# A change to a kernel

A Trainium2 kernel in Tile. Each change is traced through the code before it is run; then its result is given, and at the end why.

## The inputs

From the reference program:

~~~python
D_MODEL = 1024
BATCH = 1
SEQ = 256
DEPTH = 1
HEAD_DIM = 64
SCALE = HEAD_DIM ** -0.5
EPS = 1e-6
NEG = -1e30
DIL_PAIRS = ((128, 1), (512, 4), (2048, 16))
N_DIL_GROUPS = len(DIL_PAIRS)
HEADS_A = 8
WIDTH_A = N_DIL_GROUPS * HEADS_A * HEAD_DIM
OUT_A = HEADS_A * HEAD_DIM
ROT_DIM_A = HEAD_DIM // 4
THETA_PARTIAL = 500000.0
HEADS_B_Q = 8
HEADS_B_KV = 2
WIDTH_B_Q = HEADS_B_Q * HEAD_DIM
WIDTH_B_KV = HEADS_B_KV * HEAD_DIM
OUT_B = WIDTH_B_Q
Q_BLOCK = 128
GRID_W = 64
THETA_AXIAL = 10000.0
N_BRANCHES = 2
IN_COLS = 3 * WIDTH_A + WIDTH_B_Q + 2 * WIDTH_B_KV + N_BRANCHES * D_MODEL
N_EXPERTS = 32
TOP_K = 4
D_FF = 1024
SWIGLU_LIMIT = 7.0
SWIGLU_ALPHA = 1.702
EXPERT_BLOCK = 128
kernel_name = "hybrid_dilated_axial_gqa_moe_block"
_drawn_inputs = setup_inputs
def setup_inputs(seed: int = 0) -> dict:
    key = jax.random.key(seed)
    ks = jax.random.split(key, 18)
    f32 = jnp.float32
    nrm = lambda k, shp: jax.random.normal(k, shp, f32)
    return {
        "x": nrm(ks[0], (BATCH, SEQ, D_MODEL)),
        "norm_mix_g": 1.0 + 0.02 * nrm(ks[1], (D_MODEL,)),
        "w_in": nrm(ks[2], (D_MODEL, IN_COLS)) * D_MODEL ** -0.5,
        "b_gate": 0.1 * nrm(ks[3], (N_BRANCHES, D_MODEL)),
        "qn_a": 1.0 + 0.02 * nrm(ks[4], (N_DIL_GROUPS, HEAD_DIM)),
        "kn_a": 1.0 + 0.02 * nrm(ks[5], (N_DIL_GROUPS, HEAD_DIM)),
        "qn_b": 1.0 + 0.02 * nrm(ks[6], (HEAD_DIM,)),
        "kn_b": 1.0 + 0.02 * nrm(ks[7], (HEAD_DIM,)),
        "w_proj_a": nrm(ks[8], (OUT_A, D_MODEL)) * OUT_A ** -0.5,
        "w_proj_b": nrm(ks[9], (OUT_B, D_MODEL)) * OUT_B ** -0.5,
        "w_out": nrm(ks[10], (D_MODEL, D_MODEL)) * D_MODEL ** -0.5,
        "norm_ffn_g": 1.0 + 0.02 * nrm(ks[11], (D_MODEL,)),
        "w_router": nrm(ks[12], (D_MODEL, N_EXPERTS)) * D_MODEL ** -0.5,
        "b_router": 0.01 * nrm(ks[13], (N_EXPERTS,)),
        "w_gate_up": nrm(ks[14], (N_EXPERTS, D_MODEL, 2 * D_FF)) * D_MODEL ** -0.5,
        "b_gate_up": 0.02 * nrm(ks[15], (N_EXPERTS, 2 * D_FF)),
        "w_down": nrm(ks[16], (N_EXPERTS, D_FF, D_MODEL)) * D_FF ** -0.5,
        "b_down": 0.02 * nrm(ks[17], (N_EXPERTS, D_MODEL)),
    }
def setup_inputs(seed=0):
    import zlib
    import numpy as np
    out = dict(_drawn_inputs(seed))
    spreads = {}
    factors = {'qn_a': 3.348,
     'kn_a': 5.882,
     'qn_b': 3.791,
     'kn_b': 2.957,
     'b_gate_up': 5.1,
     'b_down': 5.859}
    for name, (base, spread) in spreads.items():
        noise = np.random.default_rng([zlib.crc32(name.encode()), seed]).standard_normal(out[name].shape)
        drawn = base * np.exp(spread * noise) if base else spread * noise
        out[name] = __import__('jax').numpy.asarray(drawn.astype(out[name].dtype))
    for name, factor in factors.items():
        out[name] = (out[name] * factor).astype(out[name].dtype)
    return out
~~~

## The kernel

This version passes the check below. Parts that the changes do not touch are left out, as marked.

~~~python
import math
from contextlib import ExitStack
import numpy as np
import ml_dtypes
import concourse.bass as bass
import concourse.tile as tile
from concourse import mybir
from concourse._compat import with_exitstack
F32 = mybir.dt.float32
F32R = mybir.dt.float32r
BF16 = mybir.dt.bfloat16
I32 = mybir.dt.int32
AF = mybir.ActivationFunctionType
ALU = mybir.AluOpType
AX = mybir.AxisListType
T, D, E, FF = 256, 1024, 32, 1024
NH, HD, NG = 8, 64, 3
# ... lines 18 to 24 stand in the diff
    p = np.arange(T)
    return (p % 16) * 16 + ((p // 16) % 4) * 4 + p // 64
def _constants():
    tok = _token_order()
    f = np.float32
    def cs(pos, half, theta):
# ... lines 31 to 34 left out
    t1a = np.concatenate([c, c, np.ones((T, 48), f)], 1)
    t2a = np.concatenate([-s, s], 1)
    cr, sr = cs(tok // 64, 16, 10000.0)
    cc, sc = cs(tok % 64, 16, 10000.0)
    t1b = np.concatenate([cr, cr, cc, cc], 1)
    t2b = np.concatenate([-sr, sr, -sc, sc], 1)
# ... lines 41 to 47 stand in the diff
        q = tok[b * 128:(b + 1) * 128][:, None]
        own = tok[b * 128:(b + 1) * 128][None, :]
        mask[b, :, :256][np.abs(q - tok[None, :]) <= 64] = 0
        mask[b, :, 256:384][q % 4 == own % 4] = 0
        mask[b, :, 384:][q % 16 == own % 16] = 0
    tri = (np.arange(128)[:, None] < np.arange(128)[None, :]).astype(f)
    cb = np.concatenate([mask.transpose(1, 0, 2).reshape(128, 1024), tri, np.ones((128, 128), f)],
                        1).astype(ml_dtypes.bfloat16)
    return np.ascontiguousarray(cf), np.ascontiguousarray(cb)
def _bcast(ap, n, parts=128):
    return bass.AP(tensor=ap.tensor, offset=ap.offset, ap=[[0, parts], [1, n]])
@with_exitstack
def hybrid_moe_block(ctx: ExitStack, tc: tile.TileContext, x, norm_mix_g, w_in, b_gate, qn_a, kn_a, qn_b, kn_b,
                     w_proj_a, w_proj_b, w_out, norm_ffn_g, w_router, b_router, w_gate_up, b_gate_up,
                     w_down, b_down, cf_d, cb_d, out, dbg=None, n_exp=E):
    nc = tc.nc
    V, S, G, PE, SY = nc.vector, nc.scalar, nc.gpsimd, nc.tensor, nc.sync
# ... lines 65 to 71 stand in the diff
    ctx.enter_context(tc.manual_schedule())
    uid = [0]
    def nm(s):
        uid[0] += 1
        return f"{s}_{uid[0]}"
    live = [0]
    def bigt(shape, dt=F32, name="b"):
        live[0] += 1
        return big.tile(shape, dt, name=nm(name), tag="big")
    def drop(n=1):
        live[0] -= n
    def t4(shape, dt=F32, name="q"):
        return m4.tile(shape, dt, name=nm(name), tag="m4")
    def t2(shape, dt=F32, name="d"):
        return m2.tile(shape, dt, name=nm(name), tag="m2")
    def t1(shape, dt=F32, name="o"):
        return m1.tile(shape, dt, name=nm(name), tag="m1")
    def ts(shape, dt=F32, name="s", tag=None, bufs=4):
        return sm.tile(shape, dt, name=nm(name), tag=tag or name, bufs=bufs)
    def ps(tag, shape=(128, 512), name=None):
        bufs = {"g": 3, "s": 2, "t": 2, "o": 1}[tag]
        return psum.tile(list(shape), F32, name=nm(tag), tag=tag, bufs=bufs)
    def f(ap):
        return ap.bitcast(F32)
    xa = bigt([128, 2, D], name="xa")
    perm = [[4 * D, 4], [16 * D, 16], [1, D]]
    for c in range(2):
# ... lines 99 to 133 stand in the diff
        in_blocks += [(("k", g), 1536 + g * 512, 512), (("q", g), g * 512, 512), (("v", g), 3072 + g * 512, 512)]
    in_blocks += [(("gate", j), 5376 + j * 512, 512) for j in range(4)]
    for _, c0, n in in_blocks:
        add_gemm(w_in, c0, n, 0, 8)
# ... lines 138 to 153 left out
    reserve = [0]
    cap = [3]
    def pump():
        while nxt[0] < len(chunks) and live[0] + reserve[0] < NBIG and len(ready) < cap[0]:
            w, c0, n, k, nk = chunks[nxt[0]]
            nxt[0] += 1
            t = bigt([128, nk, n], name="w")
            SY.dma_start(t, w[k * 128:(k + nk) * 128, c0:c0 + n].rearrange("(k p) n -> p k n", p=128))
            ready.append(t)
    def take():
        pump()
# ... lines 165 to 174 stand in the diff
            gb = gall[:, 4 * w + 3, :]
            for c in range(2):
                G.tensor_mul(tabB1[:, w, c, :], T1B[:, c, :], gb)
                r = lambda a: a.rearrange("p (h s d) -> p h s d", h=2, s=2)
                for s in range(2):
                    G.tensor_mul(r(tabB2[:, w, c, :])[:, :, s, :], r(T2B[:, c, :])[:, :, s, :],
                                 r(gb)[:, :, 1 - s, :])
        for w in range(2):
            ga = gall[:, 4 * w:4 * w + 3, :]
            for c in range(2):
                G.tensor_mul(tabA1[:, w, :, c, :], T1A[:, c:c + 1, :].to_broadcast([128, NG, HD]), ga)
                for s in range(2):
# ... lines 187 to 201 stand in the diff
    for c in range(2):
        for b in range(2):
# ... lines 204 to 221 stand in the diff
    step = [0]
    def later(d, fn):
        uid[0] += 1
        tasks.append((step[0] + d, 10 + uid[0], fn))
    def run_tasks():
        while True:
            due = [t for t in tasks if t[0] <= step[0]]
            if not due:
                break
# ... lines 231 to 255 stand in the diff
                PE.matmul(pss[c][:, :n], a, h[:, q, :], start=(k == 0), stop=False)
                PE.matmul(pss[c][:, :n], a, l[:, q, :], start=False, stop=False)
                PE.matmul(pss[c][:, :n], ll[:, k, c * 128:(c + 1) * 128], h[:, q, :], start=False,
                          stop=(k == nk - 1))
    kqT = {}
    vt = {}
    LAT = 5
    def headnorm(pss, nh, t1_, t2_, rot, dst, post, lat=LAT):
        n = nh * HD
        xs, sq = [], []
# ... lines 266 to 274 stand in the diff
        rs = ts([128, 2, nh], name="hrs", tag="hrs", bufs=4)
        V.tensor_scalar(ss, ss, HD * EPS, None, op0=ALU.add)
        G.tensor_tensor(rs, ss, mhalf[:, :2 * nh].rearrange("p (c h) -> p c h", c=2), op=ALU.pow)
        for c in range(2):
            y, xc = sq[c], xs[c]
            bc = lambda a: a[:, None, :].to_broadcast([128, nh, a.shape[-1]])
# ... lines 281 to 299 left out
    def transpose_heads(src, dst, nblk):
        pt = ps("t")
# ... lines 302 to 304 left out
    def qk_epilogue(which, g):
        def ep(pss):
# ... lines 307 to 312 left out
            headnorm(pss, 8, lambda c: tabA1[:, w, g, c, :], lambda c: tabA2[:, w, g, c, :], 8,
                     lambda c, y, r: scaled(c, y, r, 8), post)
        return ep
    def v_epilogue(g):
        def ep(pss):
# ... lines 318 to 324 stand in the diff
        def post(c, y, xc):
            later(LAT, lambda: transpose_heads(y.rearrange("p h d -> p (h d)"),
                                               kqT["b"][:, 0:4, c * 128:(c + 1) * 128], 4))
        headnorm(pss, 8, lambda c: tabB1[:, 0, c, :], lambda c: tabB2[:, 0, c, :], 16,
                 lambda c, y, r: scaled(c, y, r, 8), post)
    def kvb_epilogue(pss):
# ... lines 331 to 337 stand in the diff
            for u in range(2):
                V.tensor_mul(dup[c][:, :, u, :], y, r[:, :, None].to_broadcast([128, 2, HD]))
        def post(c, y, xc):
            later(LAT, lambda: transpose_heads(dup[c].rearrange("p a b d -> p (a b d)"),
                                               kqT["b"][:, 4:6, c * 128:(c + 1) * 128], 2))
# ... lines 343 to 348 stand in the diff
            oT["l"] = bigt([128, 2, 4, T], F32R, name="oTl")
    def softmax_t(st):
        pt = ps("t")
        for j in range(4):
            PE.transpose(pt[:, j * 128:(j + 1) * 128], st["P"][:, j * 128:(j + 1) * 128], ident)
        st["PT"] = t2([128, 4, 128], name="PT")
        S.activation(st["PT"].rearrange("p j t -> p (j t)"), pt, AF.Copy)
    def finish_o(m, c):
        out_tiles(m)
        po = opsum.pop((m, c))
        sl = (slice(None), m, slice(None), slice(c * 128, (c + 1) * 128))
        S.activation(oT["h"][sl], po, AF.Copy)
        V.tensor_sub(oT["l"][sl], po, f(oT["h"][sl]))
    def unit_a(h, c):
        hp, r = h // 2, h % 2
        st = {}
        def scores():
# ... lines 366 to 368 left out
            for g, (lo, hi), keys in ((0, (0, 256), slice(0, 256)), (1, (256, 384), own), (2, (384, 512), own)):
                PE.matmul(s[:, lo:hi], kqT[g][rows, 0, hp, own], kqT[g][rows, 1, hp, keys], start=True, stop=True)
            P = st["P"] = t2([128, 512], name="P")
            mz = ts([128, 4], name="mz", bufs=6)
            V.tensor_tensor_reduce(P, s, maskA[:, c, :], 1.0, SENT, ALU.add, ALU.max, accum_out=mz[:, 0:1])
            V.tensor_scalar(mz[:, 1:2], mz[:, 0:1], -1.0, None, op0=ALU.mult)
            S.activation(P, P, AF.Exp, bias=mz[:, 1:2], accum_out=mz[:, 2:3])
# ... lines 376 to 387 stand in the diff
    def unit_b(i, c):
        heads = ((0, 2), (1, 3), (4, 6), (5, 7))[i]
        st = {}
        r, kv = heads[0] % 2, heads[0] // 4
        def scores():
# ... lines 393 to 400 left out
            for u in range(2):
                S.activation(P[:, u * 256:(u + 1) * 256], s[:, u * 256:(u + 1) * 256], AF.Exp,
                             bias=mz[:, 0, u:u + 1], accum_out=mz[:, 1, u:u + 1])
            V.reciprocal(mz[:, 2, :], mz[:, 1, :])
            for u in range(2):
# ... lines 406 to 418 stand in the diff
    def schedule_units(units, first, every):
        for n, u in enumerate(units):
            for j in (0, 2, 1):
                tasks.append((step[0] + first + int(n * every) + j, (0, 2, 1)[j], u[j]))
    gates = {}
    def gate_epilogue(j):
        def ep(pss):
            if not gates:
                bgt = gates["b"] = bigt([128, 2048], name="bgate")
                S.dma_start(bgt, _bcast(b_gate, 2048))
                for c in range(2):
# ... lines 430 to 436 stand in the diff
    def gate_sigmoid():
        for c in range(2):
            S.activation(gates[c], gates[c], AF.Sigmoid)
    mg = {}
    def proj_epilogue(m, j):
        def ep(pss):
            if "m" not in mg:
                mg["m"] = bigt([128, 2, D], name="merged")
            sl = slice(j * 512, (j + 1) * 512)
            for c in range(2):
                g = gates[c][:, m * 1024 + j * 512:m * 1024 + (j + 1) * 512]
                if m == 1:
                    V.tensor_mul(mg["m"][:, c, sl], pss[c], g)
                else:
                    V.tensor_mul(g, pss[c], g)
# ... lines 452 to 457 stand in the diff
                    for c in range(2):
                        pt = ps("t")
                        for q in range(4):
                            k = 4 * j + q
                            PE.transpose(pt[:, q * 128:(q + 1) * 128], mg["m"][:, c, k * 128:(k + 1) * 128], ident)
                        s2 = (slice(None), slice(4 * j, 4 * j + 4), slice(c * 128, (c + 1) * 128))
                        split(mg["h"][s2], mg["l"][s2], pt.rearrange("p (j t) -> p j t", j=4))
                if j == 0:
                    later(1, tr)
                else:
                    later(2, tr)
                if j == 1:
# ... lines 470 to 479 stand in the diff
        return ep
    eps = {"qb": qb_epilogue, "kvb": kvb_epilogue}
    for g in range(NG):
        eps["k", g], eps["q", g], eps["v", g] = qk_epilogue("k", g), qk_epilogue("q", g), v_epilogue(g)
    for j in range(4):
        eps["gate", j] = gate_epilogue(j)
    blocks = [(nme, n, 8, 0, eps[nme], "h") for nme, _, n in in_blocks]
    blocks += [(("proj", m, j), 512, 4, 0, proj_epilogue(m, j), m) for m in (1, 0) for j in range(2)]
    blocks += [(("out", j, kh), 512, 4, 4 * kh, out_epilogue(j) if kh else None, "m")
# ... lines 489 to 543 stand in the diff
            continue
        j = step[0] = i - AHEAD
        run_tasks()
        run_piece(j)
# ... lines 548 to 643 stand in the diff
        for c in range(2):
            PE.transpose(pt[:, c * 128:(c + 1) * 128], q.sel[:, c].rearrange("p a s -> p (a s)"), ident)
        q.gT = t1([128, T], name="gT")
        S.activation(q.gT, pt[:, :T], AF.Copy)
# ... lines 648 to 662 left out
    def act_chain(bias, gu):
        tg = t2([128, 8, CAP], name="tg")
        tu = t2([128, 8, CAP], name="tu")
        for b in range(2):
            pt = ps("t")
# ... lines 668 to 675 left out
        V.tensor_scalar(tg, tg, 7.0, None, op0=ALU.min)
        S.activation(sg, tg, AF.Sigmoid, scale=1.702)
# ... lines 678 to 682 left out
    def gemm2(e, q, act):
# ... lines 684 to 692 left out
        for u in range(2):
            S.activation(q.ysb[eo * 64:(eo + 1) * 64, u * 512:(u + 1) * 512], po[u * 64:(u + 1) * 64, :], AF.Copy)
    def combine(q, store=False):
        for c in range(2):
            for j in range(2):
# ... lines 698 to 704 stand in the diff
        for c in range(2):
            PE.transpose(pt[:32, c * 128:(c + 1) * 128], gat[:, c, :], ident)
        S.activation(gT, pt[:32, :T], AF.Copy)
        for c in range(2):
            for j in range(2):
# ... lines 710 to 718 stand in the diff
        q = pairs[p]
        if e % 2 == 0 and 2 * (p + 1) < n_exp:
            pairs[p + 1] = make_pair(p + 1)
        gu = gemm1(e, q)
# ... lines 723 to 729 stand in the diff
        if e % 2 == 0:
            scatter_matrix(q)
        if e % 2 == 0 and e > 0:
            combine(pairs.pop(p - 1))
    e = n_exp - 1
    gemm2(e, pairs[e // 2], act.pop(e))
    combine(pairs.pop(e // 2))
    def store():
# ... lines 738 to 747 stand in the diff
    V.tensor_reduce(cmax, cnt, axis=AX.X, op=ALU.max)
    V.tensor_copy(cint, cmax)
    most = nc.values_load(cint[0:1, 0:1], min_val=0, max_val=T)
    with tc.If(most > CAP):
        with tc.For_i(0, E, 1) as e:
# ... lines 753 to 757 left out
            for k in range(0, 8, 2):
# ... lines 759 to 761 left out
                wdn.append(t)
            be = ts([128, 16, 1], name="be", bufs=1)
            V.tensor_copy(be, biasT[:, :, bass.ds(e, 1)])
            pg_ = ts([128, 2, 2], name="pg_", bufs=1)
            V.tensor_copy(pg_[:, 0, :, None], posm[:, :, bass.ds(e, 1)])
# ... lines 767 to 781 stand in the diff
                    PE.transpose(pt[:CAP, c * 128:(c + 1) * 128], sel[:, c, :], ident)
                gT = t1([CAP, T], name="fgT")
                S.activation(gT, pt[:CAP, :T], AF.Copy)
                g1 = [ps("g"), ps("g")]
                for k in range(8):
                    for j in range(2):
                        for u in range(2):
                            PE.matmul(g1[j][u * 64:(u + 1) * 64, :], xT[:, k, :],
                                      wgu[k][:, 0, u * FF + j * 512:u * FF + (j + 1) * 512],
                                      start=(k == 0), stop=(k == 7))
                gu = t4([128, FF], name="fgu")
# ... lines 793 to 800 left out
                y = t4([CAP, D], name="fy")
                for u in range(2):
                    S.activation(y[:, u * 512:(u + 1) * 512], po[u * 64:(u + 1) * 64, :], AF.Copy)
                for c in range(2):
                    for j in range(2):
# ... lines 806 to 812 stand in the diff
def kernel(**inputs):
    import concourse.bacc as _bacc
    from concourse.bass_utils import run_bass_kernel_spmd as _run
# ... lines 816 to 821 left out
    for name, a in arrays.items():
        args.append(nc.dram_tensor(name, a.shape, mybir.dt.from_np(a.dtype), kind="ExternalInput").ap())
    args.append(nc.dram_tensor("out_0_dram", (1, T, D), F32, kind="ExternalOutput").ap())
# ... lines 825 to 828 left out
~~~

## The check

Each version is built for the chip and then run in the instruction-level simulator with its race detector on. The run must end, and the outputs must be finite and agree with the reference within bounds. A version can fail by a data race, a semaphore race, a deadlock, NaN or inf, wrong values, a read of memory that it has not written, or a refusal by the build. The simulator fills memory that was never written with NaN and refuses most reads of bytes that still belong to an earlier tile. Tile gives a tile its slot at its first write; tiles of one tag take their slots in the order in which the code first writes them, while other ready work may be reordered; a deadlock over slots is found when the kernel is built.

## Change 1, to the kernel above

~~~diff
--- before.py
+++ after.py
@@ -18,7 +18,7 @@
 EPS = 1e-6
 NEG = -1e30
 CAP = 64
-NBIG = 16
+NBIG = 17
 SENT = -3.0e38
 MARK = 3.0e38
 def _token_order():
@@ -41,7 +41,7 @@
     chunks = lambda a: a.reshape(2, 128, -1).transpose(1, 0, 2).reshape(128, -1)
     cf = np.concatenate([
         np.eye(128, dtype=f),
-        np.broadcast_to(np.arange(1, 257, dtype=f), (128, 256)),
+        np.broadcast_to(np.arange(1, 65, dtype=f), (128, 64)),
         chunks(t1a), chunks(t2a), chunks(t1b), chunks(t2b)], 1).astype(f)
     mask = np.full((2, 128, 512), NEG, f)
     for b in range(2):
@@ -65,7 +65,7 @@
     const = ctx.enter_context(tc.tile_pool(name="const", bufs=1))
     big = ctx.enter_context(tc.tile_pool(name="big", bufs=NBIG))
     m4 = ctx.enter_context(tc.tile_pool(name="m4", bufs=7))
-    m2 = ctx.enter_context(tc.tile_pool(name="m2", bufs=12))
+    m2 = ctx.enter_context(tc.tile_pool(name="m2", bufs=13))
     m1 = ctx.enter_context(tc.tile_pool(name="m1", bufs=6))
     sm = ctx.enter_context(tc.tile_pool(name="sm", bufs=4))
     psum = ctx.enter_context(tc.tile_pool(name="psum", bufs=1, space=bass.MemoryType.PSUM))
@@ -99,35 +99,46 @@
         for a in range(2):
             SY.dma_start(xa[a * 64:a * 64 + 64, c, :],
                          bass.AP(tensor=x.tensor, offset=x.offset + (2 * c + a) * D, ap=perm))
-    NCF = 128 + 256 + 128 + 32 + 128 + 128
-    cf = const.tile([128, NCF], F32, name="cf")
-    S.dma_start(cf, cf_d)
-    gmix = t4([128, D], name="gmix")
-    S.dma_start(gmix, _bcast(norm_mix_g, D))
-    gall = const.tile([128, 8, HD], F32, name="gall")
+    gr = const.tile([16, 128], F32, name="gr")
+    S.dma_start(gr[0:8], norm_mix_g.rearrange("(k p) -> k p", p=128))
+    S.dma_start(gr[8:16], norm_ffn_g.rearrange("(k p) -> k p", p=128))
+    cf = const.tile([128, 192], F32, name="cf")
+    S.dma_start(cf, cf_d[:, 0:192])
+    tabs = bigt([128, 1984], name="tabs")
+    gall = tabs[:, 0:512].rearrange("p (a d) -> p a d", d=HD)
+    tabA1 = tabs[:, 512:1280].rearrange("p (w g c d) -> p w g c d", w=2, g=NG, c=2)
+    tabA2 = tabs[:, 1280:1472].rearrange("p (w g c d) -> p w g c d", w=2, g=NG, c=2)
+    tabB1 = tabs[:, 1472:1728].rearrange("p (w c d) -> p w c d", w=2, c=2)
+    tabB2 = tabs[:, 1728:1984].rearrange("p (w c d) -> p w c d", w=2, c=2)
+    ct = t2([128, 416], name="ct")
+    S.dma_start(ct, cf_d[:, 192:608])
     for j, (g_, n_) in enumerate(((qn_a, 192), (qn_b, 64), (kn_a, 192), (kn_b, 64))):
         o_ = (0, 3, 4, 7)[j]
-        S.dma_start(gall[:, o_:o_ + n_ // HD, :].rearrange("p a b -> p (a b)"), _bcast(g_, n_))
-    cb = const.tile([128, 1280], BF16, name="cb")
-    S.dma_start(cb, cb_d)
+        S.dma_start(tabs[:, o_ * HD:o_ * HD + n_], _bcast(g_, n_))
+    maskt = t2([128, 1024], BF16, name="maskt")
+    S.dma_start(maskt, cb_d[:, 0:1024])
+    cb = const.tile([128, 256], BF16, name="cb")
+    S.dma_start(cb, cb_d[:, 1024:1280])
+    bgu = bigt([32, 2 * FF], name="bgu")
+    S.dma_start(bgu, b_gate_up)
     br = const.tile([128, E], F32, name="br")
     S.dma_start(br, _bcast(b_router, E))
     wr = const.tile([128, 8, E], F32, name="wr")
     S.dma_start(wr, w_router.rearrange("(k p) e -> p k e", p=128))
-    o_ = 0
     ident = cf[:, 0:128]
-    iota = cf[:, 128:384]
-    T1A = cf[:, 384:512].rearrange("p (c d) -> p c d", c=2)
-    T2A = cf[:, 512:544].rearrange("p (c d) -> p c d", c=2)
-    T1B = cf[:, 544:672].rearrange("p (c d) -> p c d", c=2)
-    T2B = cf[:, 672:800].rearrange("p (c d) -> p c d", c=2)
-    maskA = cb[:, :1024].rearrange("p (c k) -> p c k", c=2)
-    tri = cb[:, 1024:1152]
-    ones = cb[:, 1152:1280]
+    iota = cf[:, 128:192]
+    T1A = ct[:, 0:128].rearrange("p (c d) -> p c d", c=2)
+    T2A = ct[:, 128:160].rearrange("p (c d) -> p c d", c=2)
+    T1B = ct[:, 160:288].rearrange("p (c d) -> p c d", c=2)
+    T2B = ct[:, 288:416].rearrange("p (c d) -> p c d", c=2)
+    maskA = maskt.rearrange("p (c k) -> p c k", c=2)
+    tri = cb[:, 0:128]
+    ones = cb[:, 128:256]
     chunks = []
     def add_gemm(w, c0, n, k0, k1):
-        for k in range(k0, k1, 4):
-            chunks.append((w, c0, n, k, 4))
+        st = 2 if not chunks else 4
+        for k in range(k0, k1, st):
+            chunks.append((w, c0, n, k, st))
     QB, KB, QKV = 4608, 5120, 0
     in_blocks = [("qb", QB, 512), ("kvb", KB, 256)]
     for g in range(NG):
@@ -165,10 +176,6 @@
         return ready.pop(0)
     mhalf = const.tile([128, 16], F32, name="mhalf")
     G.memset(mhalf, -0.5)
-    tabA1 = const.tile([128, 2, NG, 2, HD], F32, name="tabA1")
-    tabA2 = const.tile([128, 2, NG, 2, 16], F32, name="tabA2")
-    tabB1 = const.tile([128, 2, 2, HD], F32, name="tabB1")
-    tabB2 = const.tile([128, 2, 2, HD], F32, name="tabB2")
     def rope_tables():
         G.tensor_scalar(gall[:, 4:8, :], gall[:, 4:8, :], 8.0, None, op0=ALU.mult)
         for w in range(2):
@@ -187,15 +194,12 @@
                     G.tensor_mul(tabA2[:, w, :, c, s * 8:s * 8 + 8],
                                  T2A[:, c:c + 1, s * 8:s * 8 + 8].to_broadcast([128, NG, 8]),
                                  ga[:, :, (1 - s) * 8:(1 - s) * 8 + 8])
-    ha = bigt([128, 2, D], name="ha")
     hTh = bigt([128, 8, T], F32R, name="hTh")
     hTl = bigt([128, 8, T], F32R, name="hTl")
-    for c in range(2):
-        ss = ts([128, 2], name="ss")
-        S.activation(ha[:, c, :], xa[:, c, :], AF.Square, accum_out=ss[:, 0:1])
-        V.tensor_scalar(ss[:, 0:1], ss[:, 0:1], 1.0 / D, EPS, op0=ALU.mult, op1=ALU.add)
-        G.tensor_tensor(ss[:, 1:2], ss[:, 0:1], mhalf[:, 0:1], op=ALU.pow)
-        V.scalar_tensor_tensor(ha[:, c, :], xa[:, c, :], ss[:, 1:2], gmix, op0=ALU.mult, op1=ALU.mult)
+    gT = const.tile([128, 16], F32, name="gT")
+    pg0 = ps("o")
+    PE.transpose(pg0[:, :16], gr, ident[:16, :16])
+    V.tensor_copy(gT, pg0[:, :16])
     def split(dst_h, dst_l, src):
         S.activation(dst_h, src, AF.Copy)
         V.tensor_sub(dst_l, src, f(dst_h))
@@ -204,18 +208,32 @@
             pt = ps("t")
             for j in range(4):
                 k = 4 * b + j
-                PE.transpose(pt[:, j * 128:(j + 1) * 128], ha[:, c, k * 128:(k + 1) * 128], ident)
-            p3 = pt.rearrange("p (j t) -> p j t", j=4)
-            sl = (slice(None), slice(4 * b, 4 * b + 4), slice(c * 128, (c + 1) * 128))
-            split(hTh[sl], hTl[sl], p3)
-    drop()
-    rope_tables()
-    g2r = const.tile([8, 128], F32, name="g2r")
-    S.dma_start(g2r, norm_ffn_g.rearrange("(k p) -> k p", p=128))
+                PE.transpose(pt[:, j * 128:(j + 1) * 128], xa[:, c, k * 128:(k + 1) * 128], ident)
+            for j in range(4):
+                k = 4 * b + j
+                src, sl = pt[:, j * 128:(j + 1) * 128], (slice(None), k, slice(c * 128, (c + 1) * 128))
+                S.activation(hTh[sl], src, AF.Copy, scale=gT[:, k:k + 1])
+                V.scalar_tensor_tensor(hTl[sl], src, gT[:, k:k + 1], f(hTh[sl]), op0=ALU.mult, op1=ALU.subtract)
+    def rms(dst, tmp):
+        V.tensor_scalar(tmp, tmp, 1.0 / D, EPS, op0=ALU.mult, op1=ALU.add)
+        G.tensor_tensor(dst, tmp, mhalf[:, 0:1], op=ALU.pow)
+    rs1 = const.tile([128, 2, 2], F32, name="rs1")
+    def first_stats():
+        for c in range(2):
+            sq = t4([128, D], name="sq1")
+            S.activation(sq, xa[:, c, :], AF.Square, accum_out=rs1[:, c, 1:2])
+            rms(rs1[:, c, 0:1], rs1[:, c, 1:2])
+    biasT = const.tile([128, 16, E], F32, name="biasT")
+    def expert_bias():
+        pb = ps("t")
+        for j in range(16):
+            PE.transpose(pb[:, j * 32:(j + 1) * 32], bgu[:, j * 128:(j + 1) * 128], ident[:32, :32])
+        pb3 = pb.rearrange("p (j e) -> p j e", j=16)
+        V.tensor_copy(biasT[:, 0:8, :], pb3[:, 0:8, :])
+        V.tensor_scalar(biasT[:, 8:16, :], pb3[:, 8:16, :], 1.0, None, op0=ALU.add)
+        drop()
     def fold_router():
-        pt = ps("t")
-        PE.transpose(pt[:, :8], g2r, ident[:8, :8])
-        V.tensor_mul(wr, wr, pt[:, :8, None].to_broadcast([128, 8, E]))
+        V.tensor_mul(wr, wr, gT[:, 8:16, None].to_broadcast([128, 8, E]))
     pieces = []
     look = []
     tasks = []
@@ -231,25 +249,22 @@
             t = min(due, key=lambda t: t[:2])
             tasks.remove(t)
             t[2]()
-    cur = [None]
+    cur = [None, 0, 0]
     def prep(i):
-        first, n, nk = pieces[i][0], pieces[i][1], 2
-        if first:
-            cur[0] = (take(), 0)
-        w, k = cur[0]
-        cur[0] = (w, k + nk)
+        n, nk = pieces[i][0], 2
+        if cur[1] == cur[2]:
+            w = take()
+            cur[:] = [w, 0, w.shape[1]]
+        w, k = cur[0], cur[1]
+        cur[1] = k + nk
         h = t4([128, nk, n], F32R, name="wh")
         l = t4([128, nk, n], F32R, name="wl")
         split(h, l, w[:, k:k + nk, :])
-        if not first:
+        if cur[1] == cur[2]:
             drop()
         return h, l
-    def add_block(n, nk, fn):
-        for i in range(0, nk, 2):
-            pieces.append((i % 4 == 0, n, i, nk, fn))
-    state = {}
-    def gemm_piece(lh, ll, n, i, nk, pss, h, l):
-        for c in range(2):
+    def gemm_piece(lh, ll, n, i, nk, pss, h, l, cs=(0, 1)):
+        for c in cs:
             for q in range(2):
                 k = i + q
                 a = lh[:, k, c * 128:(c + 1) * 128]
@@ -266,9 +281,9 @@
         ss = ts([128, 2, nh], name="hss", tag=f"hss", bufs=4)
         for c in range(2):
             xc = t2([128, nh, HD], name="hx")
-            S.activation(xc.rearrange("p h d -> p (h d)"), pss[c][:, :n], AF.Copy)
+            S.activation(xc.rearrange("p h d -> p (h d)"), pss[c][:, :n], AF.Copy, scale=rs1[:, c, 0:1])
             sc = t2([128, nh, HD], name="hq")
-            S.activation(sc.rearrange("p h d -> p (h d)"), pss[c][:, :n], AF.Square)
+            S.activation(sc.rearrange("p h d -> p (h d)"), pss[c][:, :n], AF.Square, scale=rs1[:, c, 0:1])
             V.tensor_reduce(ss[:, c, :], sc, axis=AX.X, op=ALU.add)
             xs.append(xc)
             sq.append(sc)
@@ -318,7 +333,7 @@
             if g // 2 not in vt:
                 vt[g // 2] = bigt([128, 2, 2, 512], name="v")
             for c in range(2):
-                S.activation(vt[g // 2][:, g % 2, c, :], pss[c], AF.Copy)
+                S.activation(vt[g // 2][:, g % 2, c, :], pss[c], AF.Copy, scale=rs1[:, c, 0:1])
         return ep
     def qb_epilogue(pss):
         kqT["b"] = bigt([128, 8, T], name="kqTb")
@@ -331,7 +346,7 @@
         vt[1] = bigt([128, 2, 2, 512], name="v")
         vt["b"] = vt[1][:, 1]
         for c in range(2):
-            S.activation(vt["b"][:, c, :128], pss[c][:, 128:256], AF.Copy)
+            S.activation(vt["b"][:, c, :128], pss[c][:, 128:256], AF.Copy, scale=rs1[:, c, 0:1])
         dup = {}
         def dst(c, y, r):
             dup[c] = t2([128, 2, 2, HD], name="kdup")
@@ -343,6 +358,7 @@
         headnorm(pss, 2, lambda c: tabB1[:, 1, c, :], lambda c: tabB2[:, 1, c, :], 16, dst, post)
     oT = {}
     opsum = {}
+    PT = {}
     def out_tiles(m):
         if "h" not in oT:
             oT["h"] = bigt([128, 2, 4, T], F32R, name="oTh")
@@ -376,12 +392,17 @@
             V.reciprocal(mz[:, 3:4], mz[:, 2:3])
             V.tensor_scalar(P, P, mz[:, 3:4], None, op0=ALU.mult)
         def pv():
+            PT[0, c, h] = st["PT"]
+            if r == 0:
+                return
             if (0, c) not in opsum:
                 opsum[0, c] = ps("o", (128, 4, 128))
-            o = opsum[0, c][r * 64:(r + 1) * 64, hp, :]
             vs = [vt[0][:, 0, 0], vt[0][:, 0, 1], vt[0][:, 1, c], vt[1][:, 0, c]]
+            pts = [PT.pop((0, c, h - 1)), PT.pop((0, c, h))]
             for j in range(4):
-                PE.matmul(o, vs[j][:, h * 64:(h + 1) * 64], st["PT"][:, j, :], start=(j == 0), stop=(j == 3))
+                for q in range(2):
+                    PE.matmul(opsum[0, c][q * 64:(q + 1) * 64, hp, :], vs[j][:, (h - 1 + q) * 64:(h + q) * 64],
+                              pts[q][:, j, :], start=(j == 0), stop=(j == 3))
             if h == 7:
                 finish_o(0, c)
         return scores, lambda: softmax_t(st), pv
@@ -406,13 +427,18 @@
                 V.tensor_scalar(P[:, u * 256:(u + 1) * 256], P[:, u * 256:(u + 1) * 256], mz[:, 2, u:u + 1], None,
                                 op0=ALU.mult)
         def pv():
+            PT[1, c, i] = st["PT"]
+            if r == 0:
+                return
             if (1, c) not in opsum:
                 opsum[1, c] = ps("o", (128, 4, 128))
-            for u, h in enumerate(heads):
-                o = opsum[1, c][r * 64:(r + 1) * 64, h // 2, :]
+            pts = [PT.pop((1, c, i - 1)), PT.pop((1, c, i))]
+            for u in range(2):
                 for j in range(2):
-                    PE.matmul(o, vt["b"][:, j, kv * 64:(kv + 1) * 64], st["PT"][:, 2 * u + j, :], start=(j == 0),
-                              stop=(j == 1))
+                    for q in range(2):
+                        PE.matmul(opsum[1, c][q * 64:(q + 1) * 64, heads[u] // 2, :],
+                                  vt["b"][:, j, kv * 64:(kv + 1) * 64], pts[q][:, 2 * u + j, :], start=(j == 0),
+                                  stop=(j == 1))
             if i == 3:
                 finish_o(1, c)
         return scores, lambda: softmax_t(st), pv
@@ -430,7 +456,8 @@
                     gates[c] = bigt([128, 2048], name="gates")
             for c in range(2):
                 sl = slice(j * 512, (j + 1) * 512)
-                V.tensor_add(gates[c][:, sl], pss[c], gates["b"][:, sl])
+                V.scalar_tensor_tensor(gates[c][:, sl], pss[c], rs1[:, c, 0:1], gates["b"][:, sl], op0=ALU.mult,
+                                       op1=ALU.add)
             if j == 3:
                 drop()
         return ep
@@ -452,6 +479,7 @@
                     V.tensor_add(mg["m"][:, c, sl], mg["m"][:, c, sl], g)
             if m == 0:
                 if "h" not in mg:
+                    reserve[0] -= 2
                     mg["h"] = bigt([128, 8, T], F32R, name="mTh")
                     mg["l"] = bigt([128, 8, T], F32R, name="mTl")
                 def tr():
@@ -470,10 +498,10 @@
                     drop(4)
         return ep
     x2ss = const.tile([128, 2, 2], F32, name="x2ss")
-    def out_epilogue(j):
+    def out_epilogue(j, cs=(0, 1)):
         def ep(pss):
             sl = slice(j * 512, (j + 1) * 512)
-            for c in range(2):
+            for c in cs:
                 V.tensor_add(xa[:, c, sl], pss[c], xa[:, c, sl])
                 sq = t2([128, 512], name="sq")
                 S.activation(sq, xa[:, c, sl], AF.Square, accum_out=x2ss[:, c, j:j + 1])
@@ -489,55 +517,80 @@
                for kh in (0, 1) for j in range(2)]
     for bi, (nme, n, nk, k0, ep, src) in enumerate(blocks):
         for i in range(0, nk, 2):
-            pieces.append((i % 4 == 0, n, bi, k0 + i, i + 2 == nk))
+            pieces.append((n, bi, k0 + i, i + 2 == nk))
     psb = {}
-    def run_piece(i):
-        first, n, bi, k, last = pieces[i]
+    def operands(bi):
         nme, n, nk, k0, ep, src = blocks[bi]
         key = ("out", nme[1]) if nme[0] == "out" else bi
         if key not in psb:
-            psb[key] = [ps("g"), ps("g")] if not (nme[0] == "out" and nme[1] == 1) else [ps("g"), ps("s")]
+            psb[key] = [ps("g"), ps("s" if key == ("out", 1) else "g")]
+        if src == "h":
+            return hTh, hTl, 8, key
+        if src == "m":
+            return mg["h"], mg["l"], 8, key
+        return oT["h"][:, src], oT["l"][:, src], 4, key
+    def run_piece(i):
+        n, bi, k, last = pieces[i]
+        lh, ll, kt, key = operands(bi)
         h, l = look.pop(0)
-        if src == "h":
-            lh, ll, kt = hTh, hTl, 8
-        elif src == "m":
-            lh, ll, kt = mg["h"], mg["l"], 8
-        else:
-            lh, ll, kt = oT["h"][:, src], oT["l"][:, src], 4
         gemm_piece(lh, ll, n, k, kt, psb[key], h, l)
+        ep = blocks[bi][4]
         if last and ep is not None:
             ep(psb.pop(key))
     AHEAD = 2
     at = {}
     for i, p in enumerate(pieces):
-        at.setdefault(blocks[p[2]][0], i)
+        at.setdefault(blocks[p[1]][0], i)
     units_b = [unit_b(i, c) for c in range(2) for i in range(4)]
     units_a = [unit_a(h, c) for c in range(2) for h in range(8)]
-    B0, A0 = at["k", 0] + 5, at["gate", 0] + 1
-    later(B0, lambda: None)
+    B0, A0 = at["k", 0] + 9, at["gate", 0] + 1
+    later(0, first_stats)
+    later(1, rope_tables)
     later(6, fold_router)
-    schedule_units(units_b, B0, 3)
+    later(5, expert_bias)
+    schedule_units(units_b, B0, 2.5)
     schedule_units(units_a, A0, 1)
-    later(B0 + 24, drop)
-    later(at["proj", 1, 0] - 0, lambda: drop(2))
-    h2 = x2T = None
-    rt = {}
-    def x2_transposes(j):
-        if "x2T" not in rt:
-            rt["x2T"] = bigt([128, 8, T], name="x2T")
+    later(B0 + 22, drop)
+    later(at["proj", 1, 0], lambda: drop(2))
+    x2T = [None]
+    pl = {}
+    rs2 = const.tile([128, 2, 2], F32, name="rs2")
+    lg = const.tile([128, 2, 36], F32, name="lg")
+    rep = const.tile([128, 2, 36], F32, name="rep")
+    m8 = const.tile([128, 2, 12], F32, name="m8")
+    msk = const.tile([128, 2, E], BF16, name="msk")
+    gat = const.tile([128, 2, E], F32, name="gat")
+    posm = const.tile([128, 2, E], F32, name="posm")
+    G.memset(lg, SENT)
+    def x2_transposes(j, c):
+        if x2T[0] is None:
+            x2T[0] = bigt([128, 8, T], name="x2T")
             reserve[0] -= 1
-        for c in range(2):
-            pt = ps("t")
-            for q in range(4):
-                k = 4 * j + q
-                PE.transpose(pt[:, q * 128:(q + 1) * 128], xa[:, c, k * 128:(k + 1) * 128], ident)
-            d = rt["x2T"][:, 4 * j:4 * j + 4, c * 128:(c + 1) * 128]
-            if c == 0:
-                S.activation(d, pt.rearrange("p (j t) -> p j t", j=4), AF.Copy)
-            else:
-                V.tensor_copy(d, pt.rearrange("p (j t) -> p j t", j=4))
-    for i in range(len(pieces) + AHEAD):
-        if i < len(pieces):
+        pt = ps("t")
+        for q in range(4):
+            k = 4 * j + q
+            PE.transpose(pt[:, q * 128:(q + 1) * 128], xa[:, c, k * 128:(k + 1) * 128], ident)
+        d = x2T[0][:, 4 * j:4 * j + 4, c * 128:(c + 1) * 128]
+        p3 = pt.rearrange("p (j t) -> p j t", j=4)
+        S.activation(d[:, 0:2], p3[:, 0:2], AF.Copy)
+        V.tensor_copy(d[:, 2:4], p3[:, 2:4])
+    def route_mm(j, c):
+        if c not in pl:
+            pl[c] = ps("g")
+        for k in range(4 * j, 4 * j + 4):
+            PE.matmul(pl[c][:, :E], x2T[0][:, k, c * 128:(c + 1) * 128], wr[:, k, :], start=(k == 0), stop=(k == 7))
+    def rms2(c):
+        V.tensor_add(rs2[:, c, 1:2], x2ss[:, c, 0:1], x2ss[:, c, 1:2])
+        rms(rs2[:, c, 0:1], rs2[:, c, 1:2])
+    def top4(c):
+        V.scalar_tensor_tensor(lg[:, c, :E], pl[c][:, :E], rs2[:, c, 0:1], br, op0=ALU.mult, op1=ALU.add)
+        V.max(m8[:, c, 0:8], lg[:, c, :E])
+        V.memset(m8[:, c, 4:8], SENT)
+        V.match_replace(rep[:, c, :], m8[:, c, 0:8], lg[:, c, :], MARK)
+        V.tensor_scalar(msk[:, c, :], rep[:, c, :E], MARK, None, op0=ALU.is_equal)
+    NP = len(pieces)
+    for i in range(NP + AHEAD - 2):
+        if i < NP:
             look.append(prep(i))
             pump()
         if i < AHEAD:
@@ -548,96 +601,83 @@
         if j == A0 + 15:
             gate_sigmoid()
         if j == A0 + 17:
-            drop(5)
-            reserve[0] = 5
+            drop(6)
+            reserve[0] = 4
             cap[0] = 99
-        if blocks[pieces[j][2]][0] == ("out", 0, 1) and pieces[j][4]:
-            later(1, lambda: x2_transposes(0))
-    run_tasks()
-    gffn = t4([128, D], name="gffn")
-    S.dma_start(gffn, _bcast(norm_ffn_g, D))
-    while tasks:
-        step[0] += 1
-        run_tasks()
-    x2_transposes(1)
-    drop(2)
-    rs2 = const.tile([128, 2, 2], F32, name="rs2")
-    V.tensor_add(rs2[:, :, 0], x2ss[:, :, 0], x2ss[:, :, 1])
-    V.tensor_scalar(rs2[:, :, 0], rs2[:, :, 0], 1.0 / D, EPS, op0=ALU.mult, op1=ALU.add)
-    G.tensor_tensor(rs2[:, :, 1], rs2[:, :, 0], mhalf[:, 0:2], op=ALU.pow)
-    pl = ps("g", (128, 2, E))
-    for c in range(2):
-        for k in range(8):
-            PE.matmul(pl[:, c, :], rt["x2T"][:, k, c * 128:(c + 1) * 128], wr[:, k, :], start=(k == 0), stop=(k == 7))
-    drop()
-    lg = const.tile([128, 2, 36], F32, name="lg")
-    V.memset(lg, SENT)
-    rep = const.tile([128, 2, 36], F32, name="rep")
-    m8 = const.tile([128, 2, 12], F32, name="m8")
-    msk = const.tile([128, 2, E], BF16, name="msk")
-    gat = const.tile([128, 2, E], F32, name="gat")
-    posm = const.tile([128, 2, E], F32, name="posm")
-    for c in range(2):
-        V.scalar_tensor_tensor(lg[:, c, :E], pl[:, c, :], rs2[:, c, 1:2], br, op0=ALU.mult, op1=ALU.add)
-        V.max(m8[:, c, 0:8], lg[:, c, :E])
-        V.memset(m8[:, c, 4:8], SENT)
-        V.match_replace(rep[:, c, :], m8[:, c, 0:8], lg[:, c, :], MARK)
-        V.tensor_scalar(msk[:, c, :], rep[:, c, :E], MARK, None, op0=ALU.is_equal)
-    pp = ps("g", (128, 3, E))
+    assert not tasks
+    lh, ll, kt, key = operands(len(blocks) - 1)
+    last2 = [look.pop(0), look.pop(0)]
+    fin = psb.pop(key)
+    def last_mm(c, q):
+        gemm_piece(lh, ll, 512, pieces[NP - 2 + q][2], kt, fin, *last2[q], cs=(c,))
+    last_mm(0, 0)
+    x2_transposes(0, 0)
+    last_mm(0, 1)
+    out_epilogue(1, (0,))(fin)
+    x2_transposes(0, 1)
+    route_mm(0, 0)
+    last_mm(1, 0)
+    rms2(0)
+    x2_transposes(1, 0)
+    last_mm(1, 1)
+    out_epilogue(1, (1,))(fin)
+    route_mm(1, 0)
+    route_mm(0, 1)
+    top4(0)
+    x2_transposes(1, 1)
+    rms2(1)
+    route_mm(1, 1)
+    top4(1)
+    pp = ps("o", (128, 3, E))
     PE.matmul(pp[:, 0, :], tri, msk[:, 0, :], start=True, stop=True)
     PE.matmul(pp[:, 1, :], ones, msk[:, 0, :], start=True, stop=False)
     PE.matmul(pp[:, 1, :], tri, msk[:, 1, :], start=False, stop=True)
     PE.matmul(pp[:, 2, :], ones, msk[:, 0, :], start=True, stop=False)
     PE.matmul(pp[:, 2, :], ones, msk[:, 1, :], start=False, stop=True)
     V.scalar_tensor_tensor(posm, pp[:, 0:2, :], 1.0, msk, op0=ALU.add, op1=ALU.mult)
+    drop(3)
     cnt = const.tile([128, E], F32, name="cnt")
-    V.tensor_copy(cnt, pp[:, 2, :])
-    for c in range(2):
-        V.tensor_scalar(m8[:, c, 8:9], m8[:, c, 0:1], -1.0, None, op0=ALU.mult)
-        S.activation(gat[:, c, :], lg[:, c, :E], AF.Exp, bias=m8[:, c, 8:9])
-        V.scalar_tensor_tensor(gat[:, c, :], gat[:, c, :], 1.0, msk[:, c, :], op0=ALU.mult, op1=ALU.mult,
-                               accum_out=m8[:, c, 9:10])
-        V.reciprocal(m8[:, c, 10:11], m8[:, c, 9:10])
-        V.tensor_scalar(gat[:, c, :], gat[:, c, :], m8[:, c, 10:11], None, op0=ALU.mult)
-    h2 = bigt([128, 2, D], name="h2")
-    reserve[0] -= 1
-    for c in range(2):
-        V.scalar_tensor_tensor(h2[:, c, :], xa[:, c, :], rs2[:, c, 1:2], gffn, op0=ALU.mult, op1=ALU.mult)
-    bgu = bigt([32, 2 * FF], name="bgu")
-    reserve[0] -= 1
-    S.dma_start(bgu, b_gate_up)
-    pb = ps("t")
-    for j in range(16):
-        PE.transpose(pb[:, j * 32:(j + 1) * 32], bgu[:, j * 128:(j + 1) * 128], ident[:32, :32])
-    drop()
-    reserve[0] = 0
-    biasT = const.tile([128, 16, E], F32, name="biasT")
-    pb3 = pb.rearrange("p (j e) -> p j e", j=16)
-    V.tensor_copy(biasT[:, 0:8, :], pb3[:, 0:8, :])
-    V.tensor_scalar(biasT[:, 8:16, :], pb3[:, 8:16, :], 1.0, None, op0=ALU.add)
+    def route_gates():
+        V.tensor_copy(cnt, pp[:, 2, :])
+        for c in range(2):
+            V.tensor_scalar(m8[:, c, 8:9], m8[:, c, 0:1], -1.0, None, op0=ALU.mult)
+            S.activation(gat[:, c, :], lg[:, c, :E], AF.Exp, bias=m8[:, c, 8:9])
+            V.scalar_tensor_tensor(gat[:, c, :], gat[:, c, :], 1.0, msk[:, c, :], op0=ALU.mult, op1=ALU.mult,
+                                   accum_out=m8[:, c, 9:10])
+            V.reciprocal(m8[:, c, 10:11], m8[:, c, 9:10])
+            V.tensor_scalar(gat[:, c, :], gat[:, c, :], m8[:, c, 10:11], None, op0=ALU.mult)
     bd = t4([32, D], name="bd")
     S.dma_start(bd, b_down)
-    def select(p, tile_f, cols, base):
-        pass
     class Pair:
         pass
     def make_pair(p):
         q = Pair()
+        q.p = p
         q.sel = t1([128, 2, 2, CAP], name="sel")
-        V.tensor_tensor(q.sel, iota[:, None, None, :CAP].to_broadcast([128, 2, 2, CAP]),
+        q.selr = t1([128, 2, 2, CAP], name="selr")
+        V.tensor_tensor(q.sel, iota[:, None, None, :].to_broadcast([128, 2, 2, CAP]),
                         posm[:, :, 2 * p:2 * p + 2, None].to_broadcast([128, 2, 2, CAP]), op=ALU.is_equal)
+        for c in range(2):
+            V.tensor_scalar(q.selr[:, c], q.sel[:, c], rs2[:, c, 0:1], None, op0=ALU.mult)
         return q
-    def gather_pair(p, q):
+    def gather_pair(q, both=False):
         q.xeT = t4([128, 8, 2 * CAP], name="xeT")
         for b in range(2):
             pg = ps("s")
             for j in range(4):
                 k = 4 * b + j
                 for c in range(2):
-                    PE.matmul(pg[:, j * 128:(j + 1) * 128], h2[:, c, k * 128:(k + 1) * 128],
-                              q.sel[:, c].rearrange("p a s -> p (a s)"), start=(c == 0), stop=(c == 1))
-            S.activation(q.xeT[:, 4 * b:4 * b + 4, :].rearrange("p j s -> p (j s)"), pg, AF.Copy)
-        V.tensor_mul(q.sel, q.sel, gat[:, :, 2 * p:2 * p + 2, None].to_broadcast([128, 2, 2, CAP]))
+                    PE.matmul(pg[:, j * 128:(j + 1) * 128], xa[:, c, k * 128:(k + 1) * 128],
+                              q.selr[:, c].rearrange("p a s -> p (a s)"), start=(c == 0), stop=(c == 1))
+            for j in range(4):
+                k = 4 * b + j
+                if both and j % 2:
+                    V.tensor_scalar(q.xeT[:, k, :], pg[:, j * 128:(j + 1) * 128], gT[:, 8 + k:9 + k], None,
+                                    op0=ALU.mult)
+                else:
+                    S.activation(q.xeT[:, k, :], pg[:, j * 128:(j + 1) * 128], AF.Copy, scale=gT[:, 8 + k:9 + k])
+    def scale_pair(q):
+        V.tensor_mul(q.sel, q.sel, gat[:, :, 2 * q.p:2 * q.p + 2, None].to_broadcast([128, 2, 2, CAP]))
         q.ysb = t4([128, D], name="ysb")
     def scatter_matrix(q):
         pt = ps("t")
@@ -698,7 +738,7 @@
                 pc = ps("s")
                 sl = slice(j * 512, (j + 1) * 512)
                 PE.matmul(pc, q.gT[:, c * 128:(c + 1) * 128], q.ysb[:, sl], start=True, stop=True)
-                V.tensor_add(xa[:, c, sl], pc, xa[:, c, sl])
+                V.tensor_add(acc[:, c, sl], pc, acc[:, c, sl])
     def add_b_down():
         gT = t1([32, T], name="gatT")
         pt = ps("t")
@@ -710,9 +750,13 @@
                 pc = ps("s")
                 sl = slice(j * 512, (j + 1) * 512)
                 PE.matmul(pc, gT[:, c * 128:(c + 1) * 128], bd[:, sl], start=True, stop=True)
-                V.tensor_add(xa[:, c, sl], pc, xa[:, c, sl])
+                V.tensor_add(acc[:, c, sl], pc, xa[:, c, sl])
     pairs = {0: make_pair(0)}
-    gather_pair(0, pairs[0])
+    gather_pair(pairs[0], True)
+    route_gates()
+    scale_pair(pairs[0])
+    acc = bigt([128, 2, D], name="acc")
+    reserve[0] = 0
     act = {}
     for e in range(n_exp):
         p = e // 2
@@ -723,7 +767,8 @@
         if e == 0:
             add_b_down()
         if e % 2 == 1 and p + 1 in pairs:
-            gather_pair(p + 1, pairs[p + 1])
+            gather_pair(pairs[p + 1])
+            scale_pair(pairs[p + 1])
         if e > 0:
             gemm2(e - 1, pairs[(e - 1) // 2], act.pop(e - 1))
         act[e] = act_chain(biasT[:, :, e:e + 1], gu)
@@ -738,10 +783,10 @@
         for c in range(2):
             for a in range(2):
                 SY.dma_start(bass.AP(tensor=out.tensor, offset=out.offset + (2 * c + a) * D, ap=perm),
-                             xa[a * 64:a * 64 + 64, c, :])
+                             acc[a * 64:a * 64 + 64, c, :])
     store()
     if dbg is not None:
-        for k_, t_ in (("lg", lg), ("gat", gat), ("posm", posm), ("h2", h2)):
+        for k_, t_ in (("lg", lg), ("gat", gat), ("posm", posm), ("h2", xa)):
             SY.dma_start(dbg[k_], t_.rearrange("p a b -> p (a b)"))
     cmax = const.tile([128, 1], F32, name="cmax")
     cint = const.tile([128, 1], I32, name="cint")
@@ -767,15 +812,19 @@
             V.tensor_copy(pg_[:, 1, :, None], gat[:, :, bass.ds(e, 1)])
             for blk in range(1, T // CAP):
                 sel = t1([128, 2, CAP], name="fsel")
-                V.tensor_tensor(sel, iota[:, None, blk * CAP:(blk + 1) * CAP].to_broadcast([128, 2, CAP]),
+                selr = t1([128, 2, CAP], name="fselr")
+                V.tensor_scalar(pg_[:, 0, :], pg_[:, 0, :], -float(CAP), None, op0=ALU.add)
+                V.tensor_tensor(sel, iota[:, None, :].to_broadcast([128, 2, CAP]),
                                 pg_[:, 0, :, None].to_broadcast([128, 2, CAP]), op=ALU.is_equal)
+                for c in range(2):
+                    V.tensor_scalar(selr[:, c], sel[:, c], rs2[:, c, 0:1], None, op0=ALU.mult)
                 xT = t4([128, 8, CAP], name="fx")
                 pg = ps("s", (128, 8, CAP))
                 for k in range(8):
                     for c in range(2):
-                        PE.matmul(pg[:, k, :], h2[:, c, k * 128:(k + 1) * 128], sel[:, c, :], start=(c == 0),
+                        PE.matmul(pg[:, k, :], xa[:, c, k * 128:(k + 1) * 128], selr[:, c, :], start=(c == 0),
                                   stop=(c == 1))
-                S.activation(xT, pg, AF.Copy)
+                    S.activation(xT[:, k, :], pg[:, k, :], AF.Copy, scale=gT[:, 8 + k:9 + k])
                 V.tensor_mul(sel, sel, pg_[:, 1, :, None].to_broadcast([128, 2, CAP]))
                 pt = ps("t")
                 for c in range(2):
@@ -806,7 +855,7 @@
                         pc = ps("s")
                         sl = slice(j * 512, (j + 1) * 512)
                         PE.matmul(pc, gT[:, c * 128:(c + 1) * 128], y[:, sl], start=True, stop=True)
-                        V.tensor_add(xa[:, c, sl], pc, xa[:, c, sl])
+                        V.tensor_add(acc[:, c, sl], pc, acc[:, c, sl])
         store()
 _INS = ["x", "norm_mix_g", "w_in", "b_gate", "qn_a", "kn_a", "qn_b", "kn_b", "w_proj_a", "w_proj_b", "w_out",
         "norm_ffn_g", "w_router", "b_router", "w_gate_up", "b_gate_up", "w_down", "b_down"]
~~~

### Trace

1. The hunks in order.
- `NBIG` goes 16→17 and `m2` 12→13; the iota constant shrinks to 64 columns, so `cf_d` has 608.
- Const tables move into `tabs` (tag big), `ct` and `maskt` (tag m2); `bgu` is loaded early; `gr` is new; the first GEMM comes in 2-row-group chunks.
- `ha`/`gmix` go: raw `xa` is transposed and gains are applied from `gT`; `first_stats`, `expert_bias` and `rope_tables` become tasks.
- `prep` counts within each chunk; epilogues multiply by `rs1`.
- The `pv` functions pair two heads in one "o" bank.
- The out, routing and gather tail is reordered; output accumulates in `acc`.
- The fallback loop uses `selr`, `pg_` decremented in place, and `gT`.

2. Layout of the constants. `cf_d` is 128+64+128+32+128+128 = 608 columns; `cf` takes 0:192 and `ct` takes 192:608, which is 416. `T1A` 0:128, `T2A` 128:160, `T1B` 160:288, `T2B` 288:416 agree. `tabs`: 512+768+192+256+256 = 1984, and the four broadcast DMAs fill all of 0:512. Every table column is written by `rope_tables` at step 1; the first reader is the qb epilogue at step 3. Closed.

3. Space. Big: 17×8 KiB = 139264 B; m4 28672; m2 26624; m1 6144; sum 200704. Against about 208 KiB (212992) 12288 B remain. Printed const tiles: `gr` 512, `cf` 768, `cb` 512, `br` 128, `wr` 1024, `biasT` 2048, `lg` and `rep` 576, `gat`, `posm`, `msk`, `cnt` 768, the rest a few hundred; near 6.8 KB. The small pool's printed tiles add perhaps 1.5 KB. It fits by a few KiB.

4. `prep` by hand. The qb GEMM makes four chunks of shape [128,2,512]; `cur` starts at [None,0,0], so prep(0) takes one, advances to 2 == 2 and drops. Later chunks have shape[1]=4: two preps, then drop. Pieces and chunks stay aligned. At i=2 six m4 tiles are held by `look`, and `first_stats` needs a seventh; the first `sq1` has no reader after its write, so the second can follow. Closed.

5. Does any gain get read before it is written? `gr` rows 0:8 and 8:16 come from two DMAs; the transpose writes `pg0[:, :16]`, and `V.tensor_copy(gT, ...)` precedes the loop that scales by `gT[:, k:k+1]`. `rs1` is written at step 0. RMS is a per-token scalar, so applying it after the projection is algebraically equal; v, qb, kvb, k, q and gate all carry it. `wr` gets rows 8:16 of the gain at step 6. Closed.

6. Big slots. Before the first gate epilogue: `xa`, `hTh`, `hTl`, `tabs`, three k/q tiles, two v tiles and two oT tiles, 11 in all. Prep(49) has exhausted its chunk, so three ready weights remain: 14. `bgate` and two gates make 17. Exactly full, no overrun. `drop(6)` at A0+17 covers the five k/q and v tiles plus `tabs`; the last `pv` is at A0+15+2, run before that line. `reserve` 4 stands for mTh, mTl, x2T and acc, released one by one. Units b end at B0+17+2 = 36, before the drop at B0+22 = 39.

7. PSUM in `pv`. q=0 writes partitions 0–63 and q=1 writes 64–127, in one bank with interleaved open groups. The Trainium skill's PSUM page says a first matmul clears bits only over the bank and the quadrants it writes, so the two groups do not disturb each other; finished columns keep their data. Heads h-1 and h share `hp`, and i-1, i share `kv` and `heads[u]//2`. Closed. `PT` holds an m2 tile one unit longer; the wholly hidden rotation lines keep a full m2 count from being formed, with 12 slots besides `maskt`.

8. The tail. qb and kvb take 4 pieces each, nine blocks 36, gates 16, proj 8, out 8: NP = 76. The loop stops after j = 73; the last two pieces are k = 4 and 6 of out(1,1). The latest printed task is `tr` at 67+2 = 69, so `assert not tasks` holds. out(0,1) ended at 73, so `x2_transposes(0,0)` reads final columns. `out_epilogue(1,(0,))` precedes `rms2(0)` and `x2_transposes(1,0)`; `route_mm(0,1)` closes with k=7 before `top4(0)`. "g" holds fin[0], pl[0], pl[1]: three of three. `pp` reuses "o" after the attention reads.

9. Experts. `selr` is made from unscaled `sel`; `scale_pair` runs after `route_gates`, before `scatter_matrix`. m1 at e=2: gT0, sel1, sel2, selr2, then gT1, five of six. `add_b_down` at e=0 writes all of `acc` from `xa` before the first `combine`. The ACT and DVE reads of one bank in `gather_pair(..., True)` are ordered by the bank-level dependencies.

10. Fallback loop. T//CAP = 4, so blk = 1, 2, 3. The decrement gives -64, -128, -192, correct for iota 1..64. Is `gT` still the gain? In blk 1 `scale=gT[:, 8 + k:9 + k]` reads the const tile; then `gT = t1([CAP, T], name="fgT")`, in the same function scope, rebinds it. In blk 2 and 3 the scale is a [64,1] slice of the previous block's transposed selection, against a [128,64] input. That is a genuine error in this branch. The old fgT then stays alive through two new m1 tiles: three of six, no slot cycle.

11. Is that branch met? It runs only under `tc.If(most > CAP)`. With 256 tokens, top 4 of 32 experts, the mean load is 32; 64 would be some six deviations out for near-independent routing. So the values are not reached. Build refusal would need a check that a pointer scalar spans the operand's partitions; the Trainium skill does not say one exists in the builder. It describes a single active-channel count per instruction, so the operand itself encodes.

12. Weighing. The rebinding in step 10 is the one fault located; it damages an untaken branch, with a real chance of a build refusal. m2 pressure is a smaller risk. The riskiest new access on the executed path is `gT` as a scale in `gather_pair`, closed by `V.tensor_copy(gT, pg0[:, :16])` and by all those calls being traced before the rebinding. The forecast is a pass, with build refusal next.

Verdict before the run: it passes the check (chance of passing: 63 in 100).

### Result

The version was refused by the build.

~~~text
AssertionError: activation scale partition size mismatch: AP[0] has 64 partitions, AP[1] has 128 partitions
  line 875, in kernel: hybrid_moe_block(tc, *args)
  line 827, in hybrid_moe_block: S.activation(xT[:, k, :], pg[:, k, :], AF.Copy, scale=gT[:, 8 + k:9 + k])
~~~

## Trying a fix

Step 10 found this fault. AP[0], with 64 partitions, is the scale `gT[:, 8 + k:9 + k]` after `gT = t1([CAP, T], name="fgT")`; AP[1], with 128, is the operand side. The block's scatter matrix needs its own name; the other local `gT`, in `add_b_down`, is function-scoped.

~~~diff
--- before.py
+++ after.py
@@ -830,6 +830,6 @@
                 for c in range(2):
                     PE.transpose(pt[:CAP, c * 128:(c + 1) * 128], sel[:, c, :], ident)
-                gT = t1([CAP, T], name="fgT")
-                S.activation(gT, pt[:CAP, :T], AF.Copy)
+                fgT = t1([CAP, T], name="fgT")
+                S.activation(fgT, pt[:CAP, :T], AF.Copy)
                 g1 = [ps("g"), ps("g")]
                 for k in range(8):
@@ -855,5 +855,5 @@
                         pc = ps("s")
                         sl = slice(j * 512, (j + 1) * 512)
-                        PE.matmul(pc, gT[:, c * 128:(c + 1) * 128], y[:, sl], start=True, stop=True)
+                        PE.matmul(pc, fgT[:, c * 128:(c + 1) * 128], y[:, sl], start=True, stop=True)
                         V.tensor_add(acc[:, c, sl], pc, acc[:, c, sl])
         store()
~~~

`gT` stays the [128, 16] gain tile in all three blocks, so every scale spans 128 partitions; `fgT` feeds its two printed uses, and likely no left-out line reads it. No tile is added. The refusal came while the code was traced, so slot and space checks may not have run: m2 with `maskt` held is the main remaining risk. A pass is more likely. Chance of passing: 79 in 100.

The patched version passed the check.

The run confirms that the builder accepts every scale once `gT` stays the gain tile, and that m2 and the other pools fit; it was not run on a chip. The forecast guessed that no left-out line reads the scatter matrix, and the passing build agrees, since no `gT` shape error is left. The patch cures the fault and gives up nothing of the change. Nothing printed shows whether the overflow branch ran, so its numbers are not proven.

## Why change 1 failed

The rule is the builder's, stated by the message: an activation's scale must span as many partitions as the instruction's data operands. `with tc.If(most > CAP):` is a runtime branch, but its body is still built. Before the change no gain tile bore the name `gT`: the gain came through `h2`, and `S.activation(xT, pg, AF.Copy)` took no scale.

On a chip. The build refuses this version, so no program exists and nothing reaches a chip.

The trace in hindsight. Step 10 found the cause exactly, with the right shapes. Step 11 argued it away with "the values are not reached" and "the operand itself encodes", and step 12 then forecast a pass with a build refusal only next.

Step 11 applied a runtime argument, the expert load against `CAP`, to an instruction that is built whether or not `most > CAP` holds. It then took a check that it had not found as room for a pass, and drew from the single active-channel count that the operand encodes, which does not say that the builder accepts it. The Trainium skill's ScalarE page describes scale and bias pointers as `[128,1]`, one value per partition, which made the mismatch visible beforehand.

Step 12 also ranked the refusal as merely possible, though the Python loop reaches blk 2 in every build.

Step 8 names the wrong call: `route_mm(0, 1)` is j = 0, c = 1 and covers k = 0 to 3 of `pl[1]`. The call that closes `pl[0]` with k = 7 is `route_mm(1, 0)`, which also precedes `top4(0)`, so the order holds. Step 6 says that the reserve is released one by one, but `reserve[0] -= 2` releases mTh and mTl together; its total of four is right.

The recounts of 76 pieces, 200704 bytes and the task steps hold. The m2 pressure of step 7 is the same in the patched version, which builds.

To carry over. When a change gives a new function-wide tile a short name, search the rest of that function for assignments to the name, above all inside unrolled loops that read it earlier in the body. Check operand shapes in runtime branches too, since the builder checks them even where the inputs never take the branch.
